# A change to a kernel

A Trainium2 kernel in raw Bass. Each change is traced through the code before it is run; then its result is given, and at the end why.

## The inputs

From the reference program:

~~~python
D_MODEL = 1024
BATCH = 1
SEQ = 512
DEPTH = 1
DEC_BATCH = 8
DEC_SEQ = 8
PAST_LEN = 2048
PAGE_SIZE = 128
D_INNER = 2 * D_MODEL
SSD_HEAD_DIM = 64
SSD_HEADS = D_INNER // SSD_HEAD_DIM
SSD_GROUPS = 8
SSD_STATE = 128
SSD_CONV = 4
SSD_CHUNK = 128
CONV_DIM = D_INNER + 2 * SSD_GROUPS * SSD_STATE
ATT_HEADS = 16
ATT_HEAD_DIM = 64
KV_HEADS = 4
GQA_REP = ATT_HEADS // KV_HEADS
ATT_WIDTH = ATT_HEADS * ATT_HEAD_DIM
KV_WIDTH = KV_HEADS * ATT_HEAD_DIM
MOBA_BLOCK = 256
MOBA_TOPK = 3
Q_BLOCK = 128
ROT_DIM = ATT_HEAD_DIM // 4
ROPE_THETA = 500000.0
MEM_TOKENS = 256
MEM_HEADS = 4
MEM_HEAD_DIM = 256
MEM_WIDTH = MEM_HEADS * MEM_HEAD_DIM
D_FF = 2816
FFN_CONV = 3
N_BRANCH = 3
RMS_EPS = 1e-6
NEG_INF = -1e30
IN_SPLITS = (D_INNER, CONV_DIM, SSD_HEADS, ATT_WIDTH, KV_WIDTH, KV_WIDTH, MEM_WIDTH, N_BRANCH * D_MODEL)
D_IN_PROJ = D_INNER + CONV_DIM + SSD_HEADS + ATT_WIDTH + 2 * KV_WIDTH + MEM_WIDTH + N_BRANCH * D_MODEL
~~~

The reference program's inputs, by name, type and shape:

~~~text
x_prompt: float32 [1, 512, 1024]
x_sample: float32 [8, 8, 1024]
cache_k: float32 [1, 160, 128, 4, 64]
cache_v: float32 [1, 160, 128, 4, 64]
cache_mem_k: float32 [1, 8, 256, 4, 256]
cache_mem_v: float32 [1, 8, 256, 4, 256]
state_ssm: float32 [1, 8, 32, 64, 128]
state_conv: float32 [1, 8, 3, 4096]
state_ffn_conv: float32 [1, 8, 2, 5632]
page_table: int32 [8, 16]
mem_prompt: float32 [1, 256, 1024]
norm1_w: float32 [1, 1024]
w_in: float32 [1, 1024, 11808]
ssd_conv_w: float32 [1, 4, 4096]
ssd_conv_b: float32 [1, 4096]
dt_bias: float32 [1, 32]
a_log: float32 [1, 32]
d_skip: float32 [1, 32]
ssd_norm_w: float32 [1, 2048]
mem_norm_w: float32 [1, 1024]
w_mem_kv: float32 [1, 1024, 2048]
w_ssd_out: float32 [1, 2048, 1024]
w_attn_out: float32 [1, 1024, 1024]
w_mem_out: float32 [1, 1024, 1024]
w_o: float32 [1, 1024, 1024]
norm2_w: float32 [1, 1024]
w_up: float32 [1, 1024, 5632]
ffn_conv_w: float32 [1, 3, 5632]
ffn_conv_b: float32 [1, 5632]
w_down: float32 [1, 2816, 1024]
final_norm_w: float32 [1024]
~~~

## The kernel

This version passes the check below. Parts that the changes do not touch are left out, as marked.

~~~python
from collections import namedtuple
from contextlib import ExitStack
import numpy as np
import concourse.bass as bass
from concourse import mybir
F32 = mybir.dt.float32
F32R = mybir.dt.float32r
ALU = mybir.AluOpType
ACT = mybir.ActivationFunctionType
AX = mybir.AxisListType.X
P = 128
D = 1024
KT = D // P
SEQ = 512
NB, DT = 8, 8
TS = NB * DT
T = SEQ + TS
HALF = T // 2
CH = SEQ // P
HEADS = 32
GROUPS = 8
GH = HEADS // GROUPS
SCONV, FCONV = 4, 3
# ... lines 24 to 33 left out
PAST, PAGE = 2048, 128
NPG = PAST // PAGE
MEM = 256
EPS = 1e-6
NEG = -1e30
def offsets(parts):
    at, out = 0, {}
# ... lines 41 to 44 left out
CST, CST_W = offsets([
# ... lines 46 to 48 left out
CST_A = CST["rot"][0]
FEA, FEA_W = offsets([
# ... lines 51 to 67 left out
FFN_PIECES = (8, 8, 6)
class Chain:
    def __init__(self, eng, sem):
        self.e, self.sem, self.base, self.i, self.per, self.local = eng, sem, 0, None, 0, 0
# ... lines 72 to 84 left out
def build_program(nc, io):
    ctx = ExitStack()
    with ctx:
        def sb(name, shape, dt=F32):
            return ctx.enter_context(nc.sbuf_tensor(name, shape, dt))
        def stage_sb(stack, name, shape, dt=F32):
            return stack.enter_context(nc.sbuf_tensor(name, shape, dt))
        def sem(name):
            return ctx.enter_context(nc.semaphore(name))
        cst = sb("cst", [P, CST_A])
        fea = sb("fea", [P, FEA_W])
        xn_hi, xn_lo = sb("xn_hi", [P, KT, T], F32R), sb("xn_lo", [P, KT, T], F32R)
        y_hi, y_lo = sb("y_hi", [P, KT, T], F32R), sb("y_lo", [P, KT, T], F32R)
        merged = sb("merged", [P, KT, T])
# ... lines 99 to 106 left out
        def c_(name, p=P):
            at, w = CST[name]
            return cst[0:p, at:at + w] if at < CST_A else cst_b[0:p, at - CST_A:at - CST_A + w]
# ... lines 110 to 112 left out
        ident, ones = c_("ident"), c_("ones")
        dps = ctx.enter_context(nc.psum_tensor("dps", [P, 2, 2, 512], F32))
        psA = ctx.enter_context(nc.psum_tensor("psA", [P, 512], F32))
        psLE = ctx.enter_context(nc.psum_tensor("psLE", [P, 2, 512], F32))
        psL, psE = psLE[:, 0, :], psLE[:, 1, :]
        psY = ctx.enter_context(nc.psum_tensor("psY", [P, 512], F32))
# ... lines 119 to 121 left out
        dense_full = [sem("dense_full0"), sem("dense_full1")]
        dense_free = [sem("dense_free0"), sem("dense_free1")]
# ... lines 124 to 129 left out
        def stage_end(e, own):
            ended[own] += 1
            count = ended[own]
            e.drain().then_inc(stage_done[own], 1)
            for other in range(3):
                e.wait_ge(stage_done[other], count)
        def from_one(count):
            return count + 1
        def two(ap):
            return ap.rearrange("p (h c) -> p h c", h=2)
        def slot(n0, u, i=0, nb=0):
            return (n0 + u) % 2, (n0 + u) // 2 + i * (nb // 2)
        def pe_dense(pe, tile, hi, lo, nk=KT, width=T, ready=None, part=None):
            par, k0 = tile
            first, end = part or (0, nk)
            if first == 0:
                pe.wait_ge(w_split[par], from_one(k0 + 1))
                pe.wait_ge(dense_free[par], k0)
            spans = [(0, 0, width)] if width <= 512 and width != T else [(0, 0, HALF), (1, HALF, HALF)]
            for k in range(first, end):
                if ready:
                    pe.wait_ge(ready[0], ready[1] + k)
                wh, wl = w_hi[:, par, k * P:(k + 1) * P], w_lo[:, par, k * P:(k + 1) * P]
                for j, (w, a) in enumerate(((wh, hi), (wh, lo), (wl, hi))):
                    for b, c0, cw in spans:
                        mm = pe.matmul(dps[:, par, b, 0:cw], w, a[:, k, c0:c0 + cw],
                                       start=(k == 0 and j == 0), stop=(k == nk - 1 and j == 2))
            if end == nk:
                mm.then_inc(dense_full[par], 1)
        nstream = [0]
        def take(count):
            n = nstream[0]
            nstream[0] += count
            return n
# ... lines 164 to 166 left out
        def norm_stage(name, src, wname, hi, lo, width=T, ready={}, plain=None, summed=None, meanwhile=None):
# ... lines 168 to 290 left out
        def cols(ap2, off, w=1):
            return ap2[:, bass.ds(off, w)]
# ... lines 293 to 724 left out
        dt_e, dt_l, dt_t, dt_f = (sem(f"dt_{k}") for k in ("exp", "ln", "tr", "full"))
# ... lines 726 to 844 left out
        def merge_stage(name):
            st = ExitStack()
            gth = stage_sb(st, f"{name}_gth", [P, 2, T])
            tmp = stage_sb(st, f"{name}_tmp", [P, 2, T])
            st.close()
            n0 = take(2 * KT)
            before = merges[0] * KT
            merges[0] += 1
            def pe_f(pe):
                with pe.Fori(0, KT // 2) as i:
                    for u in range(4):
                        gate = u % 2 == 0
                        pe_dense(pe, slot(n0, u, i, 4), xn_hi if gate else y_hi, xn_lo if gate else y_lo)
            def act_f(act):
                with act.Fori(0, KT // 2) as i:
                    for u in (0, 2):
                        par, k0 = slot(n0, u, i, 4)
                        act.wait_ge(merged_done, i * 2 + before)
                        act.wait_ge(dense_full[par], from_one(k0 + 1))
                        act.activation(two(gth[:, u // 2, :]), dps[:, par, :, 0:HALF], ACT.Tanh, scale=0.5).then_inc(dense_free[par], 1)
            def dve_f(dve):
                link = chains["dve"]
                with dve.Fori(0, KT // 2) as i:
                    link.enter(i, 2)
                    for j in range(2):
                        gp, gk = slot(n0, 2 * j, i, 4)
                        par, k0 = slot(n0, 2 * j + 1, i, 4)
                        mv = merged[:].rearrange("p k t -> p (k t)")[:, bass.ds((i * 2 + j) * T, T)]
                        dve.wait_ge(dense_free[gp], gk + 1)
                        dve.wait_ge(dense_full[par], from_one(k0 + 1))
                        ps = dps[:, par, :, 0:HALF]
                        dve.scalar_tensor_tensor(two(tmp[:, j, :]), two(gth[:, j, :]), 1.0, ps, ALU.add, ALU.mult).then_inc(dense_free[par], 1)
                        dve.wait_ge(dense_free[par], k0 + 1)
                        link(dve.tensor_tensor(mv, mv, tmp[:, j, :], ALU.add))
                        dve.sem_inc(merged_done, 1)
                link.leave(KT // 2)
            return Stage(pe_f, act_f, dve_f)
        def merge_first():
# ... lines 883 to 899 left out
            def dve_f(dve):
# ... lines 901 to 904 left out
                dve.wait_ge(dense_free[par], k0 + 1)
                for m in range(KT):
                    par, k0 = MIXER_AT["late", 0, m]
                    mv, t = merged[:, m, :], tmp[:, m % 2, :]
                    dve.wait_ge(dense_full[par], from_one(k0 + 1))
                    dve.tensor_tensor(two(t), two(mv), dps[:, par, :, 0:HALF], ALU.add).then_inc(dense_free[par], 1)
                    dve.wait_ge(dense_free[par], k0 + 1)
                    dve.scalar_tensor_tensor(mv, gates[m], 1.0, t, ALU.add, ALU.mult).then_inc(merged_done, 1)
            return Stage(pe_f, act_f, dve_f)
        merge0 = merge_first()
# ... lines 915 to 924 stand in the diff
        raw, ropet = ps_("raw", [P, T]), ps_("ropet", [P, T])
        ident_r, causal_r = ps_("ident_r", [P, P], F32R), ps_("causal_r", [P, P], F32R)
        k_hi, k_lo = ps_("k_hi", [P, 2, SEQ], F32R), ps_("k_lo", [P, 2, SEQ], F32R)
        keys_only = ExitStack()
        vs = stage_sb(keys_only, "vs", [P, 2, T])
# ... lines 930 to 938 left out
        vt_full, vt_copied = sem("vt_full"), sem("vt_copied")
        kv_out, cst_b_in = sem("kv_out"), sem("cst_b_in")
        n_kv = take(4)
        def rope(dve, link, dst, n_done, n_rot, banks=psLE):
            dve.wait_ge(rot_full, n_rot)
            dve.tensor_tensor(two(ropet[:]), two(c_("sin")), banks[:, :, 0:HALF], ALU.mult)
            link(dve.tensor_tensor(dst, raw[:], c_("cos"), ALU.mult))
            dve.tensor_tensor(dst, dst, ropet[:], ALU.add).then_inc(rope_done, 1)
            dve.wait_ge(rope_done, n_done)
        def pe_rot(pe, src, mat, done, banks=psLE):
            for b in range(2):
                mm = pe.matmul(banks[:, b, 0:HALF], mat, src[:, b * HALF:(b + 1) * HALF], start=True, stop=True)
            mm.then_inc(done, 1)
        def pe_kv(pe):
            def rotated(j):
                par, k0 = slot(n_kv, j)
                pe.wait_ge(dense_free[par], k0 + 1)
# ... lines 956 to 960 left out
            pe_dense(pe, slot(n_kv, 2), xn_hi, xn_lo)
            rotated(1)
            pe_dense(pe, slot(n_kv, 3), xn_hi, xn_lo)
            par, k0 = slot(n_kv, 3)
            pe.wait_ge(dense_free[par], k0 + 1)
            for c in range(CH):
                bank = psA if c < 2 else psY
                for j in range(2):
# ... lines 969 to 976 stand in the diff
                act.wait_ge(rope_done, j + 1)
                act.activation(k_hi[:, j, :], ks[:, j, 0:SEQ], ACT.Copy).then_inc(khi_ready, 1)
            def value(u):
                par, k0 = slot(n_kv, u)
                act.wait_ge(dense_full[par], from_one(k0 + 1))
                act.activation(two(vs[:, u - 2, :]), dps[:, par, :, 0:HALF], ACT.Copy).then_inc(dense_free[par], 1)
            act.dma_start(cst_b[:], io["cst"][:, CST_A:CST_W]).then_inc(cst_b_in, 16)
            for u in range(2):
                par, k0 = slot(n_kv, u)
                act.wait_ge(dense_full[par], from_one(k0 + 1))
                if u:
                    act.wait_ge(rope_done, 1)
                act.activation(two(raw[:]), dps[:, par, :, 0:HALF], ACT.Copy).then_inc(dense_free[par], 1)
# ... lines 990 to 993 left out
            for u in (2, 3):
                par, k0 = slot(n_kv, u)
                act.wait_ge(dense_free[par], k0 + 1)
            act.dma_start(io["kv_t"][:, 2:4, :], vs[:]).then_inc(kv_out, 16)
            act.dma_start(io["kv_t"][:, 0:2, :], ks[:]).then_inc(kv_out, 16)
            act.wait_ge(kv_out, 32)
        def dve_kv(dve):
# ... lines 1001 to 1004 left out
            dve.tensor_copy(causal_r[:], c_("causal")).then_inc(masks_ready, 1)
            for j in range(2):
                rope(dve, link, ks[:, j, :], j + 1, j + 1)
            for j in range(2):
                dve.wait_ge(khi_ready, j + 1)
                dve.tensor_tensor(k_lo[:, j, :], ks[:, j, 0:SEQ], k_hi[:, j, :].bitcast(F32), ALU.subtract).then_inc(klo_ready, 1)
            dve.wait_ge(vt_full, 1)
# ... lines 1012 to 1018 stand in the diff
        yhi_ready, ylo_ready = sem("yhi_ready"), sem("ylo_ready")
        qhi_ready, qlo_ready, qbd_done = sem("qhi_ready"), sem("qlo_ready"), sem("qbd_done")
        def pair_bank(t, i):
            return psLE if i % 2 == 0 else dps[:, slot(n_q, t)[0]]
# ... lines 1023 to 1033 left out
        def pe_rotate(pe, t):
            par, k0 = slot(n_q, t)
            pe.wait_ge(dense_free[par], k0 + 1)
            pe_rot(pe, raw, c_("rot"), rot_full, dps[:, par])
        def pe_scores_q(pe, t, i):
            bank, q, j = pair_bank(t, i), t % 2, t // 4
# ... lines 1040 to 1044 left out
            for n, (a, b) in enumerate(((q_hi2, k_hi), (q_lo2, k_hi), (q_hi2, k_lo))):
                for hh in range(2):
                    rows = slice(hh * 64, hh * 64 + 64)
# ... lines 1048 to 1103 left out
        def act_exp_q(act, t, i):
            act.wait_ge(s_max, t * CH + i + 1)
            for hh in range(2):
                ins = act.activation(probs(i)[:, hh, :], pair_bank(t, i)[:, hh, 0:(i + 1) * P], ACT.Exp, bias=nmax[:, i, hh:hh + 1],
                                     accum_out=psum_[:, i, hh:hh + 1])
            ins.then_inc(s_exp, 1)
        def act_turned(act, t, i):
            for n, heads in enumerate(turn_groups(i)):
                act.wait_ge(t_full, turns_before(t, i) + n + 1)
                dst = prob_t[:, heads[0]:heads[-1] + 1, 0:i + 1, i * P:(i + 1) * P]
                src = psA[:, 0:len(heads) * (i + 1) * P].rearrange("p (h k q) -> p h k q", h=len(heads), q=P)
# ... lines 1115 to 1144 left out
        def dve_sample_q(dve, t):
            j, u = t // 4, t % 4
            for g in range(2):
                rows, col = slice(g * 64, g * 64 + 64), g * 32 + u * DT
# ... lines 1149 to 1159 left out
        def dve_y_q(dve, t):
            dve.wait_ge(yhi_ready, t + 1)
            dve.tensor_tensor(y_lo[:, t, 0:SEQ], psY[:], y_hi[:, t, 0:SEQ].bitcast(F32), ALU.subtract).then_inc(ylo_ready, 1)
        def dve_q(dve):
# ... lines 1164 to 1184 left out
                    dve_sample_q(dve, t + 1)
            dve_norm_q(dve, link, KT - 1, 3)
            dve_y_q(dve, KT - 1)
# ... lines 1188 to 1401 stand in the diff
        vm = ms("vm", [P, 2, D])
        kc = ms("kc", [P, NB, 2, MEM])
        vc = ms("vc", [P, NB, 2, MEM])
# ... lines 1405 to 1408 left out
        normm = norm_stage("normm", memx, "memn", y_hi, y_lo, width=MEM, ready={0: ((mem_in, 16),)})
# ... lines 1410 to 1413 left out
        def pe_mem(pe):
# ... lines 1415 to 1418 left out
            for par in range(2):
                pe.wait_ge(dense_free[par], (n_mem + 2 * KT) // 2 if (n_mem % 2 == 0) else (n_mem + 2 * KT + 1 - par) // 2)
            for kt in range(2):
                for j in range(KT):
# ... lines 1423 to 1425 left out
                    bank = psA if r % 2 == 0 else psY
# ... lines 1427 to 1443 left out
        def dve_mem(dve):
            for r in range(4):
                dve.wait_ge(vmt_full, r + 1)
                bank = psA if r % 2 == 0 else psY
# ... lines 1448 to 1469 left out
        def pe_scores_h(pe, h, i):
            bank = h_bank(i)
            if i == "sample":
# ... lines 1473 to 1476 left out
                for half in range(2):
                    for kt in range(2):
                        for r in range(4):
                            rows, at = quarter(half, r)
# ... lines 1481 to 1667 left out
        def dve_residual(dve, n0, link=None, done=None):
# ... lines 1669 to 1759 left out
        def ffn_part(j0, count, first, ahead):
            skip = 0 if first else 1
# ... lines 1762 to 1765 left out
            done = norm_count[0] * KT
# ... lines 1767 to 1803 left out
        yt = stage_sb(fo_, "yt", [P, KT, T])
# ... lines 1805 to 1808 left out
        def act_out(act):
            act.dma_start(io["ftails"], ftails[:].rearrange("p n k -> p (n k)")).then_inc(out_done, 16)
            for part in range(4):
                act.wait_ge(norm_sems[5], y_from + 2 * part + 2)
                at = slice(2 * part, 2 * part + 2)
                act.dma_start(io["y_t"][:, at, :], yt[:, at, :]).then_inc(out_done, 16)
# ... lines 1815 to 1824 stand in the diff
            pool.sem_inc(w_taken, 1)
            pool.tensor_scalar(w_hi[:, par, :], w_raw[:, par, :], 1.0, 1.0, ALU.mult, ALU.mult).then_inc(w_hi_done, 1)
            pool.wait_ge(w_hi_done, i * 2 + (par + 1))
            for piece in range(4):
# ... lines 1829 to 1863 stand in the diff
            norm1.pe(pe)
            pe_dense(pe, MIXER_AT["dt", 0, 0], xn_hi, xn_lo, ready=(norm_lo, 1))
            stage_end(pe, 0)
# ... lines 1867 to 1869 left out
            stage_end(pe, 0)
            pe_kv(pe)
            stage_end(pe, 0)
# ... lines 1873 to 1880 stand in the diff
            stage_end(pe, 0)
            pe_mem(pe)
            stage_end(pe, 0)
            pe_h(pe)
            stage_end(pe, 0)
            merge2.pe(pe)
            stage_end(pe, 0)
# ... lines 1888 to 1898 left out
        def _(act):
            act.sem_inc(f_hi, 1)
# ... lines 1901 to 1903 left out
            stage_end(act, 1)
            act_dt(act)
            act_mixer(act)
# ... lines 1907 to 1922 stand in the diff
            act_mem(act)
            stage_end(act, 1)
            act_h(act)
            stage_end(act, 1)
            merge2.act(act)
            stage_end(act, 1)
# ... lines 1929 to 1939 left out
        def _(dve):
            dve.sem_inc(f_a, 1)
            dve.sem_inc(f_conv, 1)
            chains["dve"] = Chain(dve, dve_step)
            norm1.dve(dve)
            stage_end(dve, 2)
# ... lines 1946 to 1948 left out
            stage_end(dve, 2)
            dve_kv(dve)
            stage_end(dve, 2)
# ... lines 1952 to 1959 stand in the diff
            dve_mem(dve)
            stage_end(dve, 2)
            dve_h(dve)
            stage_end(dve, 2)
            merge2.dve(dve)
            stage_end(dve, 2)
# ... lines 1966 to 1975 left out
def weight_stream(w_in, w_ssd_out, w_attn_out, w_mem_kv, w_mem_out, w_o, w_up, w_down):
    tiles = []
    def add(w, column, row=0):
        tile = np.zeros((D, P), w.dtype)
        block = w[row:row + D, column:column + P]
        tile[:block.shape[0], :block.shape[1]] = block
        tiles.append(tile.reshape(KT, P, P).transpose(1, 0, 2).reshape(P, D))
# ... lines 1983 to 1987 left out
    gate_at = qm_at + D
# ... lines 1989 to 1994 left out
    across = np.concatenate([heads_across(t) for t in range(KT)])
    def branch(number, w):
        for m in range(KT):
            add(w_in, gate_at + number * D + m * P)
            add(w, m * P)
    for kind, g, m in MIXER:
        if kind == "dt":
            add(w_in, dt_at)
        elif kind == "in":
            add(w_in, in_columns(g)[m])
        elif kind == "gate":
            add(w_in, gate_at + m * P)
        else:
            add(w_ssd_out, m * P, 0 if kind == "out" else D)
    for column in (k_at, k_at + P, v_at, v_at + P):
        add(w_in, column)
# ... lines 2011 to 2017 stand in the diff
        add(w_in, qm_at + m * P)
    branch(2, w_mem_out)
# ... lines 2020 to 2022 left out
    for piece, count in enumerate(FFN_PIECES):
        first, last = piece == 0, piece == len(FFN_PIECES) - 1
        for _ in range(count + first - last):
# ... lines 2026 to 2031 left out
def constants():
    out = np.zeros((P, CST_W), np.float32)
    def put(name, a):
        at, _ = CST[name]
# ... lines 2036 to 2045 left out
    rot, swap = np.zeros((P, P)), np.zeros((P, P))
# ... lines 2047 to 2053 left out
    at = np.arange(2 * TS - DT)[None] - (TS - DT)
# ... lines 2055 to 2059 left out
    cos, sin = np.ones((P, T)), np.zeros((P, T))
# ... lines 2061 to 2069 left out
def per_feature(inp):
    out = np.zeros((P, FEA_W), np.float32)
    def put(name, a):
        at, _ = FEA[name]
# ... lines 2074 to 2077 left out
    def rows(a, tiles):
# ... lines 2079 to 2116 left out
    arrays, io = {}, {}
# ... lines 2118 to 2120 left out
        io[name] = nc.dram_tensor(f"{name}_dram", a.shape, mybir.dt.from_np(a.dtype), kind="ExternalInput").ap()
    for name, shape in outs.items():
        io[name] = nc.dram_tensor(f"{name}_dram", shape, F32, kind="ExternalOutput").ap()
# ... lines 2124 to 2142 left out
~~~

## The check

Each version is built for the chip and then run in the instruction-level simulator with its race detector on. The run must end, and the outputs must be finite and agree with the reference within bounds. A version can fail by a data race, a semaphore race, a deadlock, NaN or inf, wrong values, a read of memory that it has not written, or a refusal by the build. The simulator fills memory that was never written with NaN and refuses most reads of bytes that still belong to an earlier tile.

## Change 1, to the kernel above

~~~diff
--- before.py
+++ after.py
@@ -915,10 +915,9 @@
         att = ExitStack()
         as_ = lambda n, s, d=F32: stage_sb(att, n, s, d)
         ks = as_("ks", [P, 2, T])
-        v_new = as_("v_new", [TS, 256])
+        v_new = as_("v_new", [P, 256])
         cst_b = as_("cst_b", [P, CST_W - CST_A])
         qbd = as_("qbd", [P, 2, NB, 64])
-        ys = as_("ys", [64, 16, TS])
         pro = ExitStack()
         ps_ = lambda n, s, d=F32: stage_sb(pro, n, s, d)
         v_tok = ps_("v_tok", [P, CH, 256])
@@ -969,8 +968,9 @@
                     mm = pe.transpose(bank[:, (c % 2) * 256 + j * P:(c % 2) * 256 + (j + 1) * P], vs[:, j, c * P:(c + 1) * P], ident)
             mm.then_inc(vt_full, 1)
             pe.wait_ge(vt_copied, 1)
-            for j in range(2):
-                mm = pe.transpose(psA[0:TS, j * P:(j + 1) * P], vs[:, j, SEQ:T], ident)
+            for half in range(2):
+                for j in range(2):
+                    mm = pe.matmul(psA[half * TS:half * TS + TS, j * P:(j + 1) * P], vs[:, j, SEQ:T], ident, start=True, stop=True)
             mm.then_inc(vt_full, 1)
         def act_kv(act):
             def key_high(j):
@@ -1012,7 +1012,7 @@
             dve.tensor_copy(v_tok[:, 0:2, :], psA[:].rearrange("p (c f) -> p c f", c=2))
             dve.tensor_copy(v_tok[:, 2:4, :], psY[:].rearrange("p (c f) -> p c f", c=2)).then_inc(vt_copied, 1)
             dve.wait_ge(vt_full, 2)
-            dve.tensor_copy(v_new[:], psA[0:TS, 0:256]).then_inc(vt_copied, 1)
+            dve.tensor_copy(v_new[:], psA[:, 0:256]).then_inc(vt_copied, 1)
         n_q = take(KT)
         s_full, s_max, s_exp, p_norm = sem("s_full"), sem("s_max"), sem("s_exp"), sem("p_norm")
         t_full, t_copied, pv_full = sem("t_full"), sem("t_copied"), sem("pv_full")
@@ -1188,214 +1188,291 @@
             dve.wait_ge(ylo_ready, KT)
             dve.wait_ge(qbd_done, KT)
         n_pages_at = nstream[0]
+        n_gate1, n_late1 = take(KT), take(KT)
+        CHUNKS = NPG // 4
+        STEPS_S = NB * CHUNKS
         sam = ExitStack()
         sa = lambda n, s, d=F32: stage_sb(sam, n, s, d)
+        kpg = [None] + [sa(f"kpg{c}", [P, 4, 256]) for c in range(1, CHUNKS)]
+        vpg = sa("vpg", [P, CHUNKS, 4, 256])
+        pt_s = sa("pt_s", [P, 2, 4, P])
+        own, pt_own, own_out, prod = sa("own", [P, NB, TS]), sa("pt_own", [P, CH, P]), sa("own_out", [P, 2, NB // 2 * 64]), sa("prod", [P, 8, 64])
+        gates1 = sa("gates1", [P, KT, T])
+        nbm, ssum, gs = sa("nbm", [P, NB, 9]), sa("ssum", [P, NB, 9]), sa("gs", [P, NB, 8])
+        cmp1, cmp2, rank, skip = sa("cmp1", [P, 8, 8]), sa("cmp2", [P, 8, 8]), sa("rank", [P, 8]), sa("skip", [P, 8])
+        nm, factor, share, total = sa("nm", [P, 1]), sa("factor", [P, 9]), sa("share", [P, 9]), sa("total", [P, 2])
+        red, yo = sa("red", [P, 64]), sa("yo", [P, 64])
         ptab = sa("ptab", [1, NB * NPG], mybir.dt.int32)
-        kpg = sa("kpg", [P, 2, 4, 256])
-        vpg = sa("vpg", [P, 4, 4, 256])
-        sc = sa("sc", [P, 2, PAST + TS])
-        pt_s = sa("pt_s", [P, NPG, P])
-        pt_own = sa("pt_own", [TS, P])
-        qb = sa("qb", [P, 2, 64])
-        gs, bmx, cmp1, cmp2 = sa("gs", [P, 8]), sa("bmx", [P, 9]), sa("cmp1", [P, 8, 8]), sa("cmp2", [P, 8, 8])
-        rank, bias, nm, ssum = sa("rank", [P, 8]), sa("bias", [P, 9]), sa("nm", [P, 1]), sa("ssum", [P, 9])
-        total = sa("total", [P, 2])
-        yf = pt_s[:, 0:CH, :].rearrange("p c (k t) -> p (c k) t", k=2)
-        yo = sa("yo", [P, 64])
-        def yf_flat(r0, r1):
-            return by_pair(pt_s[r0:r1, 0:CH, :].rearrange("p c (k t) -> p (c k t)", k=2))
+        kpg[0] = sa("kpg0", [P, 4, 256])
+        tables = cst_b[:, CST["cos"][0] - CST_A:CST["cos"][0] - CST_A + 2 * T].rearrange("p (u t) -> p u t", u=2)
+        sc = tables[:, :, 0:512]
         sam.close(); att.close()
-        k_landed, v_landed = ([sem(f"{k}_landed{slot_}") for slot_ in range(n)] for k, n in (("k", 2), ("v", 4)))
-        pt_in, b_qb, b_s, b_sc, b_own, b_bias, b_exp = (sem(f"b_{k}") for k in ("pt", "qb", "s", "sc", "own", "bias", "exp"))
-        b_t, b_tc, b_pv, b_yo, b_vused, b_yt, b_ys = (sem(f"b_{k}") for k in ("t", "tc", "pv", "yo", "vused", "yt", "ys"))
-        sw_s, sw_y = sem("sw_s"), sem("sw_y")
-        sam_start = sem("sam_start")
-        def load_pages(dma, b, c, buf, src, landed, used, count):
-            _, pages = nc.values_load_multi_w_load_instructions(ptab[0:1, bass.ds(b * NPG + c * 4, 4)], engines=(dma.engine,),
+        k_landed, v_landed = ([sem(f"{k}_landed{slot_}") for slot_ in range(CHUNKS)] for k in "kv")
+        pt_in, sam_start = sem("pt_in"), sem("sam_start")
+        b_s, b_sum, b_exp, b_t, b_tc, b_vused = (sem(f"b_{k}") for k in ("s", "sum", "exp", "t", "tc", "vused"))
+        b_rank, b_factor, b_taken, b_yo, b_out, b_yhi, b_ylo = (
+            sem(f"b_{k}") for k in ("rank", "factor", "taken", "yo", "out", "yhi", "ylo"))
+        own_s, own_ready, own_exp, own_t, own_tc, own_pv, own_done = (
+            sem(f"own_{k}") for k in ("s", "ready", "exp", "t", "tc", "pv", "done"))
+        gate1_done = sem("gate1_done")
+        def load_pages(dma, n, buf, src, landed, used, count):
+            _, pages = nc.values_load_multi_w_load_instructions(ptab[0:1, n * 4:n * 4 + 4], engines=(dma.engine,),
                                                                 min_val=0, max_val=src.shape[0] - 1)
-            dma.wait_ge(used, count)
+            if count > 0:
+                dma.wait_ge(used, count)
             for k in range(4):
-                dma.dma_start(buf[:, c % len(landed), k, :], src[bass.ds(pages[k], 1), :, :].rearrange("o p f -> (o p) f")).then_inc(landed[c % len(landed)], 16)
-        def sp_keys(sp):
+                dma.dma_start(buf[:, k, :], src[bass.ds(pages[k], 1), :, :].rearrange("o p f -> (o p) f")).then_inc(landed, 16)
+        def load_keys(dma, n):
+            load_pages(dma, n, kpg[n % CHUNKS], io["k_pages"], k_landed[n % CHUNKS], b_s, n - CHUNKS + 1)
+        def load_values(dma, n):
+            load_pages(dma, n, vpg[:, n % CHUNKS], io["v_pages"], v_landed[n % CHUNKS], b_vused, n - CHUNKS + 1)
+        def sp_pages(sp):
             sp.wait_ge(sam_start, 1)
             sp.dma_start(ptab[:], io["page_table"]).then_inc(pt_in, 16)
             sp.wait_ge(pt_in, 16)
-            with sp.Fori(0, NB) as b:
-                for c in range(4):
-                    load_pages(sp, b, c, kpg, io["k_pages"], k_landed, b_s, from_one(b * 5 + (c - 1 if c >= 2 else 0)))
+            load_keys(sp, 0)
+            sp.wait_ge(sam_start, 2)
+            for b in range(NB):
+                for c in range(CHUNKS):
+                    if b or c:
+                        load_keys(sp, b * CHUNKS + c)
+                    if c == 2:
+                        load_tile(sp, n_gate1 + b + 2)
+                load_values(sp, b * CHUNKS + 3)
         def pool_values(pool):
             pool.wait_ge(pt_in, 16)
-            with pool.Fori(0, NB) as b:
-                for c in range(4):
-                    load_pages(pool, b, c, vpg, io["v_pages"], v_landed, b_vused, b * 4 + (c + 1))
-        own_sc = dps[:, 1, 1, 0:TS]
-        def pe_scores(pe, b, c):
-            if c == CHUNKS:
-                pe.wait_ge(b_own, b)
+            pool.wait_ge(sam_start, 2)
+            for b in range(NB):
+                for c in range(3):
+                    load_values(pool, b * CHUNKS + c)
+                    if b and c == 1:
+                        split_tile(pool, n_gate1 + b + 1)
+        spare = slot(n_gate1, 1)[0]
+        own_score = dps[:, spare, 0, :].rearrange("p (b t) -> p b t", b=NB)
+        own_turn = dps[:, spare, 1, :]
+        def pe_own_scores(pe):
+            for b in range(NB):
                 for m in range(2):
-                    mm = pe.matmul(dps[m * 64:m * 64 + 64, 1, 1, 0:TS], qb[:, m, :], ks[:, m, SEQ:T], start=True, stop=True)
-                mm.then_inc(b_s, 1)
-                return
-            if c == 0:
-                pe.wait_ge(b_qb, b + 1)
-            pe.wait_ge(k_landed[c % 2], b * 128 + (c // 2 + 1) * 64)
-            pe.wait_ge(b_sc, b * 4 + (c - 1 if c >= 2 else 0))
+                    mm = pe.matmul(dps[m * 64:m * 64 + 64, spare, 0, b * TS:(b + 1) * TS], qbd[:, m, b, :], ks[:, m, SEQ:T],
+                                   start=True, stop=True)
+            mm.then_inc(own_s, 1)
+        def pe_own_turns(pe):
+            pe.wait_ge(own_exp, 1)
+            for i in range(CH):
+                mm = pe.transpose(own_turn[:, i * P:(i + 1) * P], own[:].rearrange("p b t -> p (b t)")[:, i * P:(i + 1) * P], ident)
+            mm.then_inc(own_t, 1)
+        def pe_own_values(pe):
+            pe.wait_ge(own_tc, 1)
+            for b in range(NB):
+                rows = slice(b % 2 * TS, b % 2 * TS + TS)
+                for kv in range(4):
+                    at = slice(kv * 32, kv * 32 + 32)
+                    mm = pe.matmul(dps[at, spare, b % 2, b // 2 * 64:(b // 2 + 1) * 64], pt_own[rows, b // 2, at], v_new[rows, kv * 64:kv * 64 + 64],
+                                   start=True, stop=True)
+            mm.then_inc(own_pv, 1)
+        def pe_scores(pe, n):
+            pe.wait_ge(k_landed[n % CHUNKS], (n // CHUNKS + 1) * 64)
+            if n >= 2:
+                pe.wait_ge(b_exp, n - 1)
             for m in range(2):
-                mm = pe.matmul(psLE[m * 64:m * 64 + 64, c % 2, :].rearrange("p (k t) -> p k t", k=4), qb[:, m, :],
-                               kpg[:, c % 2, :, m * P:(m + 1) * P], start=True, stop=True)
+                mm = pe.matmul(psLE[m * 64:m * 64 + 64, n % 2, :].rearrange("p (k t) -> p k t", k=4), qbd[:, m, n // CHUNKS, :],
+                               kpg[n % CHUNKS][:, :, m * P:(m + 1) * P], start=True, stop=True)
             mm.then_inc(b_s, 1)
-        def pe_turn(pe, b, q, c):
-            if c == CHUNKS:
-                pe.wait_ge(b_tc, b * 5 + 3)
-                pe.matmul(psA[0:TS, 0:P], sc[:, q, PAST:], ident, start=True, stop=True).then_inc(b_t, 1)
-                return
-            if c == 0:
-                pe.wait_ge(b_exp, b + 1)
-            pe.wait_ge(b_tc, b * 5 + (c - 1 if c >= 2 else 0))
-            bank = psA if c % 2 == 0 else psY
+        def pe_turn(pe, n):
+            pe.wait_ge(b_exp, n + 1)
+            if n:
+                pe.wait_ge(b_tc, n)
             for k in range(4):
-                mm = pe.transpose(bank[:, k * P:(k + 1) * P], sc[:, q, (c * 4 + k) * P:(c * 4 + k + 1) * P], ident)
+                mm = pe.transpose(psA[:, k * P:(k + 1) * P], sc[:, n % 2, k * P:(k + 1) * P], ident)
             mm.then_inc(b_t, 1)
-        def pe_values(pe, b, c):
-            out = [dps[kv * 32:kv * 32 + 32, 0, 0, 0:64] for kv in range(4)]
-            pe.wait_ge(b_tc, b * 5 + (c + 1))
-            if c == CHUNKS:
+        def pe_values(pe, n):
+            b, c = divmod(n, CHUNKS)
+            pe.wait_ge(b_tc, n + 1)
+            pe.wait_ge(v_landed[c], b * 64 + 64)
+            if c == 0 and b:
+                pe.wait_ge(b_taken, b)
+            for k in range(4):
+                blk = (c * 4 + k) // 2
                 for kv in range(4):
-                    mm = pe.matmul(out[kv], pt_own[:, kv * 32:kv * 32 + 32], v_new[:, kv * 64:kv * 64 + 64], start=False, stop=True)
-                mm.then_inc(b_pv, 1)
-                return
-            if c == 0:
-                pe.wait_ge(b_yo, b)
-            pe.wait_ge(v_landed[c], b * 64 + 64)
-            for k in range(4):
-                for kv in range(4):
-                    mm = pe.matmul(out[kv], pt_s[:, c * 4 + k, kv * 32:kv * 32 + 32], vpg[:, c, k, kv * 64:kv * 64 + 64],
-                                   start=(c == 0 and k == 0), stop=False)
+                    at = slice(kv * 32, kv * 32 + 32)
+                    mm = pe.matmul(psY[at, blk * 64:(blk + 1) * 64], pt_s[:, n % 2, k, at], vpg[:, c, k, kv * 64:kv * 64 + 64],
+                                   start=(k % 2 == 0), stop=(k % 2 == 1))
             mm.then_inc(b_vused, 1)
-        CHUNKS = NPG // 4
-        out_t = dps[0:64, 1, 0, 0:P]
+        def out_bank(b):
+            return slot(n_gate1, min(b, NB - 2))
         def pe_out(pe, b):
+            par, k0 = out_bank(b)
             pe.wait_ge(b_yo, b + 1)
-            pe.matmul(out_t, yo[:], ident, start=True, stop=True).then_inc(b_yt, 1)
-        def pe_both(pe, b, q, ahead=True, first=False):
-            for step in range(CHUNKS + 3):
-                if step == 1 and not first:
+            pe.wait_ge(dense_free[par], k0 + 1)
+            if b == NB - 1:
+                pe.wait_ge(b_ylo, b)
+            for g in range(2):
+                own_heads = ident.rearrange("p (m g r) -> p m g r", m=2, g=2)[:, :, g, :]
+                mm = pe.matmul(dps[g * 64:g * 64 + 64, par, 0, 0:64].rearrange("p (m r) -> p m r", m=2), yo[:], own_heads,
+                               start=True, stop=True)
+            mm.then_inc(b_out, 1)
+        def pe_gate1(pe, i, part):
+            if part == 0 and i == 1:
+                pe.wait_ge(own_done, 1)
+            if part == 0 and i >= 2:
+                pe.wait_ge(b_ylo, i - 1)
+            pe_dense(pe, slot(n_gate1, i), xn_hi, xn_lo, part=(part * 2, part * 2 + 2))
+        def pe_s(pe):
+            pe_own_scores(pe)
+            for n in range(STEPS_S + 2):
+                b, c = divmod(n, CHUNKS)
+                if n < STEPS_S:
+                    pe_scores(pe, n)
+                if c == 3 and b >= 1:
                     pe_out(pe, b - 1)
-                if ahead and step <= CHUNKS:
-                    pe_scores(pe, b + 1, step)
-                if 1 <= step <= CHUNKS + 1:
-                    pe_turn(pe, b, q, step - 1)
-                if step >= 2:
-                    pe_values(pe, b, step - 2)
-        def act_scores(act, b, q, c):
-            act.wait_ge(b_s, from_one(b * 5 + (c + 1)))
-            act.activation(sc[:, q, c * 512:(c + 1) * 512], psLE[:, c % 2, :], ACT.Copy).then_inc(b_sc, 1)
-        def act_exp(act, b, q):
-            act.wait_ge(b_bias, b + 1)
-            for n in range(8):
-                act.activation(sc[:, q, n * 256:(n + 1) * 256], sc[:, q, n * 256:(n + 1) * 256], ACT.Exp, bias=bias[:, n:n + 1],
-                               accum_out=ssum[:, n:n + 1])
-            act.activation(sc[:, q, PAST:], sc[:, q, PAST:], ACT.Exp, bias=nm[:, 0:1], accum_out=ssum[:, 8:9]).then_inc(b_exp, 1)
-        def act_values(act, b, c):
-            if c == 0:
-                act.wait_ge(b_pv, b)
-            act.wait_ge(b_t, b * 5 + (c + 1))
-            if c < CHUNKS:
-                bank = psA if c % 2 == 0 else psY
-                act.activation(pt_s[:, 4 * c:4 * c + 4, :], bank[:].rearrange("p (k r) -> p k r", k=4), ACT.Copy).then_inc(b_tc, 1)
-                return
-            act.activation(pt_own[:], psA[0:TS, 0:P], ACT.Copy).then_inc(b_tc, 1)
-        def act_both(act, b, q, ahead=True):
-            act_exp(act, b, q)
-            for step in range(CHUNKS + 2):
-                if ahead and step < CHUNKS:
-                    act_scores(act, b + 1, 1 - q, step)
-                if step >= 1:
-                    act_values(act, b, step - 1)
-        def dve_queries(dve, b):
-            dve.tensor_copy(qb[:], qbd[:].rearrange("p m b c -> p m (b c)")[:, :, bass.ds(b * 64, 64)]).then_inc(b_qb, 1)
-        def dve_scores(dve, link, b, q):
-            for c in range(4):
-                dve.wait_ge(b_sc, b * 4 + (c + 1))
-                blk = sc[:, q, c * 512:(c + 1) * 512].rearrange("p (n k) -> p n k", n=2)
-                link(dve.tensor_reduce(gs[:, 2 * c:2 * c + 2], blk, AX, ALU.add))
-                link(dve.tensor_reduce(bmx[:, 2 * c:2 * c + 2], blk, AX, ALU.max))
-            dve.wait_ge(b_s, from_one(b * 5 + 5))
-            mask = cols(cst_b, CST["own"][0] - CST_A + (TS - DT) - b * DT, TS)
-            dve.tensor_tensor(sc[:, q, PAST:], own_sc, mask, ALU.add).then_inc(b_own, 1)
-            dve.wait_ge(b_own, b + 1)
-            link(dve.tensor_reduce(bmx[:, 8:9], sc[:, q, PAST:], AX, ALU.max))
-            gm = gs[:].rearrange("p (o m) -> p o m", o=1).to_broadcast([P, 8, 8])
-            gn = gs[:].rearrange("p (n o) -> p n o", o=1).to_broadcast([P, 8, 8])
-            link(dve.tensor_tensor(cmp1[:], gm, gn, ALU.is_gt))
+                if b < NB - 1:
+                    pe_gate1(pe, b, c)
+                if n >= STEPS_S:
+                    pe_gate1(pe, NB - 1, c)
+                if n == 1:
+                    pe_own_turns(pe)
+                if 1 <= n <= STEPS_S:
+                    pe_turn(pe, n - 1)
+                if n == 3:
+                    pe_own_values(pe)
+                if n >= 2:
+                    pe_values(pe, n - 2)
+            pe_gate1(pe, NB - 1, 2)
+            pe_out(pe, NB - 1)
+            pe_gate1(pe, NB - 1, 3)
+            for m in range(KT):
+                pe_dense(pe, slot(n_late1, m), y_hi, y_lo, ready=(b_ylo, NB) if m == 0 else None)
+        def act_exp(act, n):
+            b, c = divmod(n, CHUNKS)
+            act.wait_ge(b_sum, n + 1)
+            if n >= 2:
+                act.wait_ge(b_t, n - 1)
+            for j in range(2):
+                at = slice(j * 256, j * 256 + 256)
+                blk = 2 * c + j
+                ins = act.activation(sc[:, n % 2, at], psLE[:, n % 2, at], ACT.Exp, bias=nbm[:, b, blk:blk + 1],
+                                     accum_out=ssum[:, b, blk:blk + 1])
+            ins.then_inc(b_exp, 1)
+        def act_turned_s(act, n):
+            act.wait_ge(b_t, n + 1)
+            if n >= 2:
+                act.wait_ge(b_vused, n - 1)
+            act.activation(pt_s[:, n % 2].rearrange("p k r -> p (k r)"), psA[:], ACT.Copy).then_inc(b_tc, 1)
+        def act_factor(act, b):
+            act.wait_ge(b_rank, b + 1)
+            act.activation(factor[:], nbm[:, b, :], ACT.Exp, bias=nm[:, 0:1], scale=-1.0).then_inc(b_factor, 1)
+        def out_of(b):
+            return dps[:, out_bank(b)[0], 0, 0:64].rearrange("p (k t) -> p k t", k=KT)
+        def sample_of(y, b):
+            return y[:, :, SEQ + b * DT:SEQ + (b + 1) * DT]
+        def act_y_s(act, b):
+            act.wait_ge(b_out, b + 1)
+            act.activation(sample_of(y_hi, b), out_of(b), ACT.Copy).then_inc(b_yhi, 1)
+        def act_gate1(act, i):
+            par, k0 = slot(n_gate1, i)
+            act.wait_ge(dense_full[par], from_one(k0 + 1))
+            act.activation(two(gates1[:, i, :]), dps[:, par, :, 0:HALF], ACT.Tanh, scale=0.5).then_inc(dense_free[par], 1)
+        def act_s(act):
+            act.sem_inc(sam_start, 1)
+            act.wait_ge(own_ready, 1)
+            act.activation(own[:], own[:], ACT.Exp).then_inc(own_exp, 1)
+            for n in range(STEPS_S + 1):
+                b, c = divmod(n, CHUNKS)
+                if c == 0 and b:
+                    act_factor(act, b - 1)
+                if c == 3 and b:
+                    act_y_s(act, b - 1)
+                if n < STEPS_S:
+                    act_exp(act, n)
+                if n == 1:
+                    act.wait_ge(own_t, 1)
+                    act.activation(pt_own[:].rearrange("p i r -> p (i r)"), own_turn, ACT.Copy).then_inc(own_tc, 1)
+                if n:
+                    act_turned_s(act, n - 1)
+                if n == 3:
+                    act.wait_ge(own_pv, 1)
+                    act.activation(own_out[:], dps[:, spare, :, 0:NB // 2 * 64], ACT.Copy).then_inc(own_done, 1)
+                if c == 3 and b < NB - 1:
+                    act_gate1(act, b)
+            act_y_s(act, NB - 1)
+            act_gate1(act, NB - 1)
+            act.wait_ge(b_ylo, NB)
+        def dve_own(dve, link):
+            dve.wait_ge(own_s, 1)
+            for b in range(NB):
+                mask = cols(cst_b, CST["own"][0] - CST_A + (TS - DT) - b * DT, TS)
+                ins = dve.tensor_tensor(own[:, b, :], own_score[:, b, :], mask, ALU.add)
+            link(ins)
+            link(dve.tensor_reduce(nbm[:, :, 8], own[:], AX, ALU.max, negate=True))
+            dve.tensor_tensor(own[:], own[:], nbm[:, :, 8:9].to_broadcast([P, NB, TS]), ALU.add).then_inc(own_ready, 1)
+        def dve_scores(dve, n):
+            b, c = divmod(n, CHUNKS)
+            dve.wait_ge(b_s, n + 1)
+            blk = psLE[:, n % 2, :].rearrange("p (n k) -> p n k", n=2)
+            dve.tensor_reduce(nbm[:, b, 2 * c:2 * c + 2], blk, AX, ALU.max, negate=True)
+            dve.tensor_reduce(gs[:, b, 2 * c:2 * c + 2], blk, AX, ALU.add).then_inc(b_sum, 1)
+        def dve_rank(dve, link, b):
+            gm = gs[:, b:b + 1, :].to_broadcast([P, 8, 8])
+            gn = gs[:, b, :].rearrange("p (n o) -> p n o", o=1).to_broadcast([P, 8, 8])
+            dve.wait_ge(b_sum, b * CHUNKS + CHUNKS)
+            dve.tensor_tensor(cmp1[:], gm, gn, ALU.is_gt)
             link(dve.tensor_tensor(cmp2[:], gm, gn, ALU.is_equal))
             link(dve.tensor_tensor(cmp2[:], cmp2[:], c_("blk_lt").rearrange("p (n m) -> p n m", n=8), ALU.mult))
             link(dve.tensor_tensor(cmp1[:], cmp1[:], cmp2[:], ALU.add))
             link(dve.tensor_reduce(rank[:], cmp1[:], AX, ALU.add))
-            link(dve.tensor_scalar(bias[:, 0:8], rank[:], 3.0, NEG, ALU.is_ge, ALU.mult))
-            link(dve.tensor_tensor(bmx[:, 0:8], bmx[:, 0:8], bias[:, 0:8], ALU.add))
-            link(dve.tensor_reduce(nm[:], bmx[:], AX, ALU.max, negate=True))
-            dve.tensor_scalar(bias[:, 0:8], bias[:, 0:8], nm[:, 0:1], None, ALU.add).then_inc(b_bias, 1)
-        def dve_norm(dve, link, b):
-            dve.wait_ge(b_exp, b + 1)
-            link(dve.tensor_reduce(total[:, 0:1], ssum[:], AX, ALU.add))
+            link(dve.tensor_scalar(skip[:], rank[:], 3.0, -NEG, ALU.is_ge, ALU.mult))
+            dve.wait_ge(b_exp, b * CHUNKS + CHUNKS)
+            link(dve.tensor_tensor(nbm[:, b, 0:8], nbm[:, b, 0:8], skip[:], ALU.add))
+            dve.tensor_reduce(nm[:], nbm[:, b, :], AX, ALU.min).then_inc(b_rank, 1)
+        def dve_factor(dve, link, b):
+            dve.wait_ge(b_factor, b + 1)
+            link(dve.tensor_tensor(share[:], factor[:], ssum[:, b, :], ALU.mult))
+            link(dve.tensor_reduce(total[:, 0:1], share[:], AX, ALU.add))
             link(dve.reciprocal(total[:, 1:2], total[:, 0:1]))
-        def dve_values(dve, b):
-            dve.wait_ge(b_pv, b + 1)
-            dve.tensor_scalar(yo[:], dps[:, 0, 0, 0:64], total[:, 1:2], None, ALU.mult).then_inc(b_yo, 1)
-        def dve_out(dve, b):
-            dve.wait_ge(b_yt, b + 1)
-            dve.tensor_copy(ys[:, :, bass.ds(b * DT, DT)], out_t.rearrange("p (h t) -> p h t", h=16)).then_inc(b_ys, 1)
-        def pe_s(pe):
-            pe.sem_inc(b_vused, 4)
-            for c in range(CHUNKS + 1):
-                pe_scores(pe, 0, c)
-            pe_both(pe, 0, 0, first=True)
-            for b in range(1, NB - 1):
-                pe_both(pe, b, b % 2)
-            pe_both(pe, NB - 1, 1, ahead=False)
-            pe_out(pe, NB - 1)
-            pe.wait_ge(b_ys, NB)
-            pe.matmul(by_pair(psL[:]), c_("swap", 64), heads_of(1), start=True, stop=True).then_inc(sw_s, 1)
-        def by_pair(ap):
-            return ap.rearrange("p (j u t) -> p j u t", j=2, u=4)
-        def heads_of(g):
-            return ys[:].rearrange("p (j g u) t -> p j g u t", j=2, g=2)[:, :, g, :, :]
-        def act_s(act):
-            act.sem_inc(sam_start, 1)
-            for c in range(CHUNKS):
-                act_scores(act, 0, 0, c)
-            for b in range(NB - 1):
-                act_both(act, b, b % 2)
-            act_both(act, NB - 1, 1, ahead=False)
-            act.wait_ge(sw_y, 1)
-            act.activation(y_hi[:, :, SEQ:T], yf, ACT.Copy).then_inc(yhi_ready, 1)
+            link(dve.tensor_scalar(factor[:], factor[:], total[:, 1:2], None, ALU.mult))
+        def dve_join(dve, link, b):
+            dve.wait_ge(b_vused, b * CHUNKS + CHUNKS)
+            dve.tensor_tensor(prod[:], psY[:].rearrange("p (n d) -> p n d", n=8),
+                              factor[:, 0:8].rearrange("p (n o) -> p n o", o=1).to_broadcast([P, 8, 64]), ALU.mult).then_inc(b_taken, 1)
+            dve.wait_ge(b_taken, b + 1)
+            link(dve.tensor_reduce(red[:], prod[:].rearrange("p n d -> p d n"), AX, ALU.add))
+            if b == 0:
+                dve.wait_ge(own_done, 1)
+            if b:
+                dve.wait_ge(b_out, b)
+            dve.scalar_tensor_tensor(yo[:], own_out[:, b % 2, b // 2 * 64:(b // 2 + 1) * 64], factor[:, 8:9], red[:], ALU.mult, ALU.add).then_inc(b_yo, 1)
+        def dve_y_s(dve, b):
+            dve.wait_ge(b_yhi, b + 1)
+            dve.tensor_tensor(sample_of(y_lo, b), out_of(b), sample_of(y_hi, b).bitcast(F32), ALU.subtract).then_inc(b_ylo, 1)
         def dve_s(dve):
             link = chains["dve"]
-            dve_queries(dve, 0)
-            dve_scores(dve, link, 0, 0)
-            dve_queries(dve, 1)
-            dve_norm(dve, link, 0)
-            dve_scores(dve, link, 1, 1)
-            dve_values(dve, 0)
-            for b in range(1, NB - 1):
-                dve_queries(dve, b + 1)
-                dve_norm(dve, link, b)
-                dve_out(dve, b - 1)
-                dve_scores(dve, link, b + 1, (b + 1) % 2)
-                dve_values(dve, b)
-            dve_norm(dve, link, NB - 1)
-            dve_out(dve, NB - 2)
-            dve_values(dve, NB - 1)
-            dve_out(dve, NB - 1)
-            dve.wait_ge(b_ys, NB)
-            dve.wait_ge(sw_s, 1)
-            dve.tensor_copy(yf_flat(0, 64), heads_of(0))
-            dve.tensor_copy(yf_flat(64, P), by_pair(psL[64:P])).then_inc(sw_y, 1)
-            dve.wait_ge(sw_y, 1)
-            dve.wait_ge(yhi_ready, KT + 1)
-            link(dve.tensor_tensor(y_lo[:, :, SEQ:T], yf, y_hi[:, :, SEQ:T].bitcast(F32), ALU.subtract))
-        merge1 = merge_stage("m1")
+            dve_own(dve, link)
+            for n in range(STEPS_S + 2):
+                b, c = divmod(n, CHUNKS)
+                if n < STEPS_S:
+                    dve_scores(dve, n)
+                if n == 2:
+                    dve.wait_ge(own_exp, 1)
+                    link(dve.tensor_reduce(ssum[:, :, 8], own[:], AX, ALU.add))
+                if c == 0 and b:
+                    dve_factor(dve, link, b - 1)
+                if c == 1 and b:
+                    dve_join(dve, link, b - 1)
+                if c == 3 and b:
+                    dve_y_s(dve, b - 1)
+                if c == 3:
+                    dve_rank(dve, link, b)
+            dve_y_s(dve, NB - 1)
+            for i in range(KT):
+                gp, gk = slot(n_gate1, i)
+                par, k0 = slot(n_late1, i)
+                mv, t = merged[:, i, :], tables[:, i % 2, :]
+                dve.wait_ge(dense_free[gp], gk + 1)
+                dve.wait_ge(dense_full[par], from_one(k0 + 1))
+                dve.scalar_tensor_tensor(two(t), two(gates1[:, i, :]), 1.0, dps[:, par, :, 0:HALF], ALU.add, ALU.mult).then_inc(dense_free[par], 1)
+                dve.wait_ge(dense_free[par], k0 + 1)
+                dve.tensor_tensor(mv, mv, t, ALU.add).then_inc(gate1_done, 1)
+            dve.wait_ge(gate1_done, KT)
         mm_ = ExitStack()
         ms = lambda n, s, d=F32: stage_sb(mm_, n, s, d)
         km = ms("km", [P, KT, MEM])
@@ -1815,10 +1892,11 @@
         final_waits = [(ssm_out, GROUPS * 32), (kv_out, 32), (memkv_out, 32), (out_done, 96)]
         block = ctx.enter_context(nc.Block())
         n_tiles = nstream[0]
-        ahead_of_pages = (n_pages_at + 2) // 2
         def load(sp, i, par):
             sp.wait_ge(w_split[par], from_one(i))
             sp.dma_start(w_raw[:, par, :], io["wstream"][bass.ds(i * 2 + par, 1), :, :].rearrange("o p c -> (o p) c")).then_inc(w_landed[par], 16)
+        def load_tile(sp, n):
+            load(sp, n // 2, n % 2)
         def split(pool, i, par):
             pool.wait_ge(dense_full[par], from_one(i))
             pool.wait_ge(w_landed[par], i * 16 + 16)
@@ -1829,35 +1907,32 @@
                 at = slice(piece * D // 4, (piece + 1) * D // 4)
                 ins = pool.tensor_tensor(w_lo[:, par, at], w_raw[:, par, at], w_hi[:, par, at].bitcast(F32), ALU.subtract)
             ins.then_inc(w_split[par], 1)
+        def split_tile(pool, n):
+            split(pool, n // 2, n % 2)
+        def stream(eng, one, first, end):
+            if first % 2:
+                one(eng, first // 2, 1)
+            with eng.Fori((first + 1) // 2, end // 2) as i:
+                for par in range(2):
+                    one(eng, i, par)
+            if end % 2:
+                one(eng, end // 2, 0)
         @block.sync
         def _(sp):
-            with sp.Fori(0, ahead_of_pages) as i:
-                for par in range(2):
-                    load(sp, i, par)
-            sp_keys(sp)
-            with sp.Fori(ahead_of_pages, n_tiles // 2) as i:
-                for par in range(2):
-                    load(sp, i, par)
-            if n_tiles % 2:
-                load(sp, n_tiles // 2, 0)
+            stream(sp, load, 0, n_gate1 + 2)
+            sp_pages(sp)
+            stream(sp, load, n_gate1 + 2 + NB, n_tiles)
             for written, count in final_waits:
                 sp.wait_ge(written, count)
         @block.gpsimd
         def _(pool):
             pool.sem_inc(w_split[0], 1)
             pool.sem_inc(w_split[1], 1)
-            with pool.Fori(0, ahead_of_pages) as i:
-                for par in range(2):
-                    split(pool, i, par)
+            stream(pool, split, 0, n_gate1 + 2)
             pool_values(pool)
-            with pool.Fori(ahead_of_pages, n_tiles // 2) as i:
-                for par in range(2):
-                    split(pool, i, par)
-            if n_tiles % 2:
-                split(pool, n_tiles // 2, 0)
+            stream(pool, split, n_gate1 + 1 + NB, n_tiles)
         @block.tensor
         def _(pe):
-            pe.sem_inc(b_s, 1)
             pe.sem_inc(dense_full[0], 1)
             pe.sem_inc(dense_full[1], 1)
             pe.wait_ge(cst_in, 16)
@@ -1873,8 +1948,6 @@
             pe_q(pe)
             stage_end(pe, 0)
             pe_s(pe)
-            stage_end(pe, 0)
-            merge1.pe(pe)
             stage_end(pe, 0)
             normm.pe(pe)
             pe_dense(pe, slot(n_mem, 0), y_hi, y_lo, width=MEM, ready=mem_ready)
@@ -1907,16 +1980,15 @@
             merge0.act(act)
             act_states_out(act)
             stage_end(act, 1)
+            act.sem_inc(sam_start, 1)
             act_kv(act)
             stage_end(act, 1)
             act_q(act)
             stage_end(act, 1)
             act_s(act)
-            stage_end(act, 1)
             act.dma_start(memx[:], io["mem_t"]).then_inc(mem_in, 16)
             load_head(act, 0, kc, io["mem_kt"], kc_in)
             load_head(act, 0, vc, io["mem_v"], vc_in)
-            merge1.act(act)
             stage_end(act, 1)
             normm.act(act)
             stage_end(act, 1)
@@ -1952,8 +2024,6 @@
             dve_q(dve)
             stage_end(dve, 2)
             dve_s(dve)
-            stage_end(dve, 2)
-            merge1.dve(dve)
             stage_end(dve, 2)
             normm.dve(dve)
             stage_end(dve, 2)
@@ -2011,7 +2081,10 @@
     w_q = w_in[:, q_at:q_at + D][:, across]
     for m in range(KT):
         add(w_q, m * P)
-    branch(1, w_attn_out[across])
+    for m in range(KT):
+        add(w_in, gate_at + D + m * P)
+    for m in range(KT):
+        add(w_attn_out[across], m * P)
     for m in range(2 * KT):
         add(w_mem_kv, m * P)
     for m in range(KT):
~~~

### Trace

1. Hunks in order.
 - att: `v_new` becomes `[P, 256]`, `ys` goes.
 - `pe_kv`: the last two transposes become four matmuls into both 64-partition halves of `psA`. `dve_kv` copies all 128 partitions.
 - Sample stage: new `take` for gate and late tiles; new buffers `kpg`, `vpg`, `pt_s`, `own*`, `gates1` and others; `sc` now lies over the cos/sin part of `cst_b`; new semaphores `b_*`, `own_*`, `gate1_done`. Scores, softmax per block, values, branch 1's gate and late projections and the merge are rewritten as one pipeline.
 - SP and Pool: `load_tile`, `split_tile`, `stream`.
 - PE, ACT, DVE bodies: `merge1` and one stage end go on each; ACT gains an early `sam_start` increment and starts the `memx`, `kc`, `vc` loads straight after `act_s`.
 - `weight_stream`: eight gate columns, then eight output columns.

2. Is `v_new` fully written? `psA[half * TS:half * TS + TS, ...]` covers partitions 0-63 and 64-127, columns 0-255, and the copy waits `vt_full` 2. The previous content of `psA` is taken before `vt_copied` 1, which PE awaits. Each matmul is a lone start/stop write. The duplicate is needed because `pe_own_values` takes `rows` 0-63 or 64-127. Odd and even b write to bank `b % 2`, so two row tiles never share a PSUM bank, as the Trainium skill's PSUM page demands. That place holds.

3. Do weight tiles get loaded and split exactly once? Call n_gate1 = G.
 - SP: `stream(sp, load, 0, n_gate1 + 2)` covers up to G+1; `load_tile(sp, n_gate1 + b + 2)` at c = 2 gives G+2 to G+9; the tail begins at G+10.
 - Pool: up to G+1, then `n_gate1 + b + 1` for b = 1..7 gives G+2 to G+8; the tail begins at G+9.
 - `weight_stream` puts eight gate tiles, then eight late tiles, matching `take(KT), take(KT)`.
 No gap and no repeat.

4. Does `sam_start` let SP proceed? ACT raises it to 1 before `act_kv` and to 2 in `act_s`. SP loads `ptab` and `kpg[0]` after 1, with count -3 so no wait, and everything else after 2. Whether `kpg0` and `ptab` lie past the `pro` buffers depends on left-out sizes; not decided here.

5. First trips of the pipeline.
 - n = 0: `pe_scores` waits `k_landed[0]` 64 (four pages of 16). DVE `dve_scores` waits `b_s` 1, raises `b_sum` to 1; `act_exp` waits `b_sum` 1, so the two readers of bank `psLE[:, 0]` are ordered.
 - n = 1: `pe_turn(0)` waits `b_exp` 1, writes `psA`.
 - n = 2: `pe_scores` waits `b_exp` 1, so the bank's readers are done; `pe_values(0)` waits `b_tc` 1 and `v_landed[0]` 64.
 `act_exp(2)` waits `b_t` 1 before rewriting `sc[:, 0]`; `act_turned_s(2)` waits `b_vused` 1. The double buffers are guarded.

6. Is the own-token work clear of gate tile 0? `spare` is the parity of tile 1; tile 0 goes to the other parity. Tile 1 at n = 4 runs `pe.wait_ge(own_done, 1)`, and `own_done` follows ACT's read at n = 3. Ordered.

7. Middle trip, b = 3, n = 15: `pe_out(2)` waits `b_yo` 3. DVE's `dve_join(2)` at n = 13 needs `b_vused` 12, which `pe_values(11)` at PE step 13 gives. It also needs `factor`: `dve_factor(2)` at n = 12 waits `b_factor` 3, from ACT at n = 12 after `b_rank` 3, from DVE at n = 11 after `b_exp` 12. No cycle. `pe_out(2)` writes the bank of tile 2 after `dense_free` shows it taken. Tile 4, of the same parity, begins at n = 16 with `pe.wait_ge(b_ylo, i - 1)` = 3, reached by `dve_y_s(2)` at DVE n = 15. The reuse is ordered.

8. Feeding that trip: Pool at b = 3 issues values 12 and 13, then splits G+4, which needs PE done with G+2 (n = 11) and SP's load of G+4 (b = 2, c = 2). Value 13 waits `b_vused` 10, met at PE n = 11. Tile G+4 is wanted at n = 16. No knot among SP, Pool and PE.

9. End of the loop. n = 32 and 33 run `pe_gate1(7, 0)` and `(7, 1)`; then part 2, `pe_out(pe, NB - 1)`, part 3. `pe_out(7)` waits `b_yo` 8 (`dve_join(7)` at n = 33, after `b_vused` 32) and `b_ylo` 7 (`dve_y_s(6)` at n = 31). All come. ACT then runs `act_y_s(7)`, raising `b_yhi` to 8, and DVE runs `dve_y_s(7)`, raising `b_ylo` to 8.

10. The late projections: `pe_dense(pe, slot(n_late1, m), y_hi, y_lo, ready=(b_ylo, NB) if m == 0 else None)`. How does `pe_dense` use `ready`? Its body is printed and is not touched by the diff: `for k in range(first, end):` with `part` None gives k = 0..7, and `pe.wait_ge(ready[0], ready[1] + k)`. So tile m = 0 waits `b_ylo` for 8, then 9, 10, up to 15.

11. Who can bring `b_ylo` to 9? It is made in this change by `sem(f"b_{k}")`. The only increment is `.then_inc(b_ylo, 1)` in `dve_y_s`. Its calls: `if c == 3 and b: dve_y_s(dve, b - 1)` for n = 7, 11, ..., 31, which is seven, plus `dve_y_s(dve, NB - 1)`. With n up to 33, b = 8 has only c = 0 and 1, so no extra call. Total 8. No initial increment of `b_ylo` appears, and the printed hunks give none elsewhere. The convention of step-per-k waits suits `norm_lo`, which the dt tile uses as `ready=(norm_lo, 1)`; here one increment stands for one sequence of the batch, not one k tile.

12. Consequence: PE issues the three weight-pair products of k = 0 and then waits `b_ylo` 9 for ever. `dense_full` of late tile 0 never rises. DVE, after `dve_y_s(7)`, waits `dense_full[par]` in its merge loop and stops. Pool waits to split later tiles. ACT passes `act.wait_ge(b_ylo, NB)` and then hangs at the stage end, since PE and DVE never send theirs. No schedule avoids this.

13. Remaining places. ACT's `memx`, `kc`, `vc` loads start while DVE still has to read `gates1` and `tables`, and these lie in memory closed and given again to the `mm_` buffers. `wait_ge(b_ylo, NB)` covers pages, `pt_s`, `own*` and `prod`, but not `gates1`. Whether `memx` reaches `gates1` depends on the constant widths and lines 1405 to 1408, which are left out; it stays open. The subtraction in `dve_y_s` has one PSUM and one SBUF input, legal on VectorE; the new `dve_join` reads one PSUM operand too.

14. Weighing: the hang in steps 10 to 12 is certain on every schedule and rests on printed lines only. A possible overlap in step 13 is unproved, and a space refusal cannot be totalled. Forecast: the run should stop with PE waiting for a count of `b_ylo` that is never reached, a deadlock.

Verdict before the run: it deadlocks (chance of passing: 3 in 100).

### Result

The version deadlocked.

~~~text
DeadlockException: Deadlock detected!
simulate(): machine quiescent with 42 timeline(s) still parked — deadlock:
  core 0 I-11576: parked on SemWait { wait: SyncWait { sync_type: semaphore, id: 213, ant_name: Some("b_ylo"), wait_mode: sem_ge_imm, wait_value: Some(9), wait_reg: None }, receive_overhead_ns: 29 }
  core 0 I-11595: p
~~~

## Trying a fix

Steps 10 and 11 found it: the parked wait on `b_ylo` for 9 is late tile 0 at k = 1, NB + 1, while eight increments exist. The message is cut after I-11595. One wait for NB before the late projections supplies the needed order.

~~~diff
--- before.py
+++ after.py
@@ -1341,6 +1341,7 @@
             pe_out(pe, NB - 1)
             pe_gate1(pe, NB - 1, 3)
+            pe.wait_ge(b_ylo, NB)
             for m in range(KT):
-                pe_dense(pe, slot(n_late1, m), y_hi, y_lo, ready=(b_ylo, NB) if m == 0 else None)
+                pe_dense(pe, slot(n_late1, m), y_hi, y_lo)
         def act_exp(act, n):
             b, c = divmod(n, CHUNKS)
~~~

The count 8 is reached by `dve_y_s(dve, NB - 1)`, so all sample columns of `y_hi` and `y_lo` are ready and the last `pe_out` bank is read before tile 0 overwrites it. No space or count is added. The hang may have hidden the open overlap of ACT's early `memx` load with `gates1`; the buffer order, `gates1` after `prod`, makes that unlikely but not excluded. Chance of passing: 87 in 100.

The patched version passed the check.

The run confirms the cause: with one wait for NB the pipeline ends and the outputs agree; the patched version was not run on a chip. The patch cures the fault and gives up no overlap, since the replaced call already waited for 8 before its first product. The try's reading that an overlap of `memx` with `gates1` is unlikely rests on left-out lines; the pass shows no race there, but not the layout.

## Why change 1 failed

The rule is in `pe_dense`: `pe.wait_ge(ready[0], ready[1] + k)` asks for one further increment per k tile, but each `b_ylo` increment stands for a sample sequence and covers all k tiles. Before the change `merge1` passed no `ready`; the stage end after `pe_s` ordered its reads of `y_lo`. A chip would hang as well, since the code holds no further increment for that wait; not run there.

The trace in hindsight. The forecast was right, and by the true cause. Steps 10 to 12 decided it, and they hold.

Step 13 left open whether the `memx` load reaches `gates1` before DVE has read it; that rests on left-out lines. The repair leaves that order as it was, and the patched version passed with the race detector on, so the check found no such race. Step 4's doubt about `kpg0` and `ptab` lying past the `pro` buffers also rested on left-out sizes, and the same pass raised no objection. The refusal for space mentioned in step 14 is settled: the program was built and simulated.

To carry over. When a call hands a semaphore and base count to a helper that adds a loop index to the wait, count the increments that semaphore ever gets against the helper's last wait. Where each increment stands for a whole batch entry and every k tile needs all the entries, one wait for the full count is enough.
